# A change to a kernel

A Trainium2 kernel in raw Bass for eight cores. Each change is traced through the code before it is run; then its result is given, and at the end why.

## The inputs

From the reference program:

~~~python
D_MODEL = 1024
BATCH = 1
SEQ = 512
DEPTH = 1
MLA_HEADS = 8
MLA_NOPE = 64
MLA_ROPE = 32
MLA_V = 64
MLA_Q_RANK = 384
MLA_KV_RANK = 256
RET_HEADS = 4
RET_DK = 64
RET_DV = 128
RET_CHUNK = 128
FF_DIM = 2816
Q_BLOCK = 128
ROPE_BASE = 10000.0
NORM_EPS = 1e-6
GN_EPS = 1e-6
IN_SIZES = (MLA_Q_RANK, MLA_KV_RANK, MLA_ROPE,
            RET_HEADS * RET_DK, RET_HEADS * RET_DK, RET_HEADS * RET_DV, RET_HEADS * RET_DV,
            D_MODEL, D_MODEL)
IN_WIDTH = sum(IN_SIZES)
kernel_name = "hybrid_mla_retention_gated_macaron"
_drawn_inputs = setup_inputs
def setup_inputs(seed: int = 0) -> dict:
    key = jax.random.key(seed)
    ks = jax.random.split(key, 24)
    f32 = jnp.float32
    def w(k, shape, fan_in):
        return jax.random.normal(k, (DEPTH,) + shape, f32) * (fan_in ** -0.5)
    def gain(k, n):
        return 1.0 + 0.02 * jax.random.normal(k, (DEPTH, n), f32)
    return {
        "x": jax.random.normal(ks[0], (BATCH, SEQ, D_MODEL), f32),
        "positions": jnp.broadcast_to(jnp.arange(SEQ, dtype=jnp.int32), (BATCH, SEQ)),
        "ffn1_pre_w": gain(ks[1], D_MODEL),
        "ffn1_w1": w(ks[2], (D_MODEL, 2 * FF_DIM), D_MODEL),
        "ffn1_w2": w(ks[3], (FF_DIM, D_MODEL), FF_DIM),
        "ffn1_post_w": gain(ks[4], D_MODEL),
        "mix_pre_w": gain(ks[5], D_MODEL),
        "w_in": w(ks[6], (D_MODEL, IN_WIDTH), D_MODEL),
        "mla_q_norm_w": gain(ks[7], MLA_Q_RANK),
        "mla_w_uq": w(ks[8], (MLA_Q_RANK, MLA_HEADS * (MLA_NOPE + MLA_ROPE)), MLA_Q_RANK),
        "mla_kv_norm_w": gain(ks[9], MLA_KV_RANK),
        "mla_w_ukv": w(ks[10], (MLA_KV_RANK, MLA_HEADS * (MLA_NOPE + MLA_V)), MLA_KV_RANK),
        "ret_gn_w": gain(ks[11], RET_HEADS * RET_DV),
        "w_branch_mla": w(ks[12], (MLA_HEADS * MLA_V, D_MODEL), MLA_HEADS * MLA_V),
        "w_branch_ret": w(ks[13], (RET_HEADS * RET_DV, D_MODEL), RET_HEADS * RET_DV),
        "w_out": w(ks[14], (D_MODEL, D_MODEL), D_MODEL),
        "mix_post_w": gain(ks[15], D_MODEL),
        "ffn2_pre_w": gain(ks[16], D_MODEL),
        "ffn2_w1": w(ks[17], (D_MODEL, 2 * FF_DIM), D_MODEL),
        "ffn2_w2": w(ks[18], (FF_DIM, D_MODEL), FF_DIM),
        "ffn2_post_w": gain(ks[19], D_MODEL),
    }
def setup_inputs(seed=0):
    import zlib
    import numpy as np
    out = dict(_drawn_inputs(seed))
    spreads = {}
    factors = {'ffn1_post_w': 3.93,
     'mla_q_norm_w': 8.0,
     'mla_kv_norm_w': 8.0,
     'ret_gn_w': 32.568,
     'mix_post_w': 11.041,
     'ffn2_pre_w': 19.289,
     'ffn2_post_w': 34.744}
    for name, (base, spread) in spreads.items():
        noise = np.random.default_rng([zlib.crc32(name.encode()), seed]).standard_normal(out[name].shape)
        drawn = base * np.exp(spread * noise) if base else spread * noise
        out[name] = __import__('jax').numpy.asarray(drawn.astype(out[name].dtype))
    for name, factor in factors.items():
        out[name] = (out[name] * factor).astype(out[name].dtype)
    return out
~~~

## The kernel

This version passes the check below. Parts that the changes do not touch are left out, as marked.

~~~python
import math
import concourse.bass as bass
from concourse import mybir
F32 = mybir.dt.float32
F32R = mybir.dt.float32r
I32 = mybir.dt.int32
ACT = mybir.ActivationFunctionType
ALU = mybir.AluOpType
AX = mybir.AxisListType
CORES = 8
P = 128
D = 1024
KD = D // P
T = 512
TB = T // P
OWN = T // CORES
# ... lines 17 to 20 left out
QR, KVR = 384, 256
# ... lines 22 to 24 left out
RH, RDK, RDV = 4, 64, 128
# ... lines 26 to 28 left out
HALF = D // 2
HP = HEADS // 2
# ... lines 31 to 35 left out
RING = 4
HALVES = [slice(0, T // 2), slice(T // 2, T)]
KV_UNITS = ["ckv0", "ckv1", "kr", "rk0", "rk1", "rv0", "rv1", "rv2", "rv3", "kn", "v"]
UF1 = 0
UM = UF1 + W1_UNITS + W2_UNITS
U_END = UM + len(KV_UNITS)
UNIT_OF = {name: UM + i for i, name in enumerate(KV_UNITS)}
# ... lines 43 to 49 left out
LEFT = {"p1": "a11", "p2": "a12", "p3": "s4", "p4": "a22", "p5": "s1", "p6": "s2", "p7": "s3"}
# ... lines 51 to 55 left out
SUM_AT_STEP = {name: (e, i) for e, names in SUMS.items() for i, name in enumerate(names)}
WSLOTS, STAGES = 12, 4
LEAD_SUM, LEAD_HI, LEAD_LO = 11, 9, 8
KH = KD // 2
BLOCK = KH * P
# ... lines 61 to 67 stand in the diff
             for k0 in range(0, rows, step)]
_name, _k0, _rows, _width = OWN_UNITS.pop()
OWN_UNITS += [(_name, _k0 + r, 1, _width) for r in range(_rows)]
OWN_UNIT0 = {name: [u[0] for u in OWN_UNITS].index(name) for name, _, _, _ in OWN_PRODUCTS}
OWN_SIZE = 2048
RQ = RH * RDK
CQ0 = (QR + RQ) // 2
# ... lines 75 to 81 stand in the diff
TURN_OF = [SLOT_OF[:n + 1].count(SLOT_OF[n]) for n in range(len(OWN_UNITS))]
PRE1, POST1, PREM, CKV = 0, 1, 3, 5
# ... lines 84 to 90 left out
for _name, _n in (("pre1", KD), ("post1", KD), ("prem", KD), ("qn", NQ), ("kvn", NKV), ("gn", RH),
                  ("pre2", KD), ("eps", 1), ("eps4", 1), ("freq_m", 1), ("sign_m", 1),
                  ("freq_r", 1), ("sign_r", 1), ("half_pi", 1)):
    COLS[_name] = _at
# ... lines 95 to 103 stand in the diff
            ("bm1", 5, 0), ("mT0", 6, 1), ("h1T", 0, 1), ("mT1", 4, 1), ("wo0", 2, 1), ("wo1", 3, 1), ("ssm", 6, 1), ("h2T0", 7, 1), ("h2T1", 1, 1),
# ... lines 105 to 109 left out
READ = {name: sum(r for _, b, r in PRODUCTS[:i + 1] if b == bank) for i, (name, bank, _) in enumerate(PRODUCTS)}
READERS = {name: r for name, _, r in PRODUCTS}
# ... lines 112 to 122 left out
        step = 2.0 ** (-9 - 12 * i)
# ... lines 124 to 127 left out
def build(nc, x, pos, wf1, wfast, wkv, wown, cols, consts, rows, mask, decay, out):
    top = [-(-nc.sbuf_base // 128) * 128]
    def at(name, shape, dt, offset):
        return nc.alloc_sbuf_tensor_at(name, shape, dt, offset=offset)
# ... lines 132 to 135 left out
    raw_at = top[0]
# ... lines 137 to 146 left out
    xh = place("xh", [P, KD, T], F32R)
    xl = place("xl", [P, KD, T], F32R)
    fo = at("fo", [P, KD, T], F32, xh_at)
    sq = [place(f"sq{s}", [P, T], F32) for s in range(2)]
# ... lines 151 to 157 left out
    ones, ident, pair = cst[:, 0:P], cst[:, P:2 * P], cst[:, 2 * P:3 * P]
    gain = place("gain", [P, NCOLS], F32)
    rms = place("rms", [P, TB], F32)
    rcol = place("rcol", [P, TB], F32)
    rscol = place("rscol", [P, TB], F32)
    unread = place("unread", [P, 1], F32)
    (rown, rhalf, qss, qrms, qrec, cqfac, mrms, mrec, hrms, hrec, fss, frms, frec) = [
        place(n, [P, 1], F32) for n in ("rown rhalf qss qrms qrec cqfac mrms mrec hrms hrec fss frms frec").split()]
# ... lines 166 to 185 left out
    hres = at("hres", [P, KD, T], F32, u + 90112)
# ... lines 187 to 193 left out
    wring = [at(f"wring{i}", [P, OWN_SIZE], F32, a) for i, a in enumerate(slot_at)]
    hown = at("hown", [P, HP, 2, OWN], F32, u + 65536)
    ho = at("ho", [P, KD, OWN], F32, u + 67584)
    angle_abs = at("angle_abs", [P, 2, T], F32, u + 69632)
# ... lines 198 to 205 stand in the diff
    rkT = at("rkT", [P, 2, T], F32, u + 81920)
    cos_r = at("cos_r", [P, T], F32, u + 86016)
    sin_r = at("sin_r", [P, T], F32, u + 88064)
    kr = at("kr", [P, T], F32, u + 104448)
# ... lines 210 to 216 left out
    sm = at("sm", [P, HP, T], F32, u + 98304)
    pT = [at(f"pT{i}", [P, 2, TB, P], F32, a) for i, a in enumerate((u + 81920, u + 94208))]
# ... lines 219 to 226 stand in the diff
    oT = at("oT", [P, HP, OWN], F32, raw_at + 7168)
    mg = at("mg", [P, HALF], F32, raw_at + 8192)
# ... lines 229 to 234 left out
    h2T = at("h2T", [P, HP, 2, OWN], F32, xh_at + 26624)
    mp = at("mp", [P, HALF], F32, xh_at + 28672)
# ... lines 237 to 243 stand in the diff
        return gain[:, COLS[name]:COLS[name] + n]
    sems = ("blank_ready first0 first1 first2 first3 first_hi first_lo raw0 raw1 raw2 raw3 cols_landed cst_landed hi_ready "
            "lo_ready unit_used x0 x1 x2 x3 x4 x5 x6 x7 xh_ready xl_ready sq_ready acc_ready col_ready "
            "rms_ready rc_ready dg_ready bc_ready rsb_ready rscol_ready gs_ready silu_ready sgr_ready a_ready "
            "ah_ready al_ready f_copied fs_ready h_ready pos_landed preloaded half_done chain act_chain "
# ... lines 249 to 255 stand in the diff
    sems += [f"bank{b}_read" for b in range(8)] + [f"own{i}" for i in range(SLOTS + len(INPUT_SLOTS))]
    S = {n: nc.alloc_semaphore(n) for n in sems}
    def s3(e, lhs_hi, lhs_lo, rhs_hi, rhs_lo, dst, start, stop):
        e.matmul(dst, lhs_hi, rhs_hi, start=start, stop=False, skip_group_check=True)
        e.matmul(dst, lhs_hi, rhs_lo, start=False, stop=False, skip_group_check=True)
        return e.matmul(dst, lhs_lo, rhs_hi, start=False, stop=stop, skip_group_check=True)
    def bank_free(e, name):
        before = READ[name] - READERS[name]
        if before:
            e.wait_ge(S[f"bank{BANK[name]}_read"], before)
    def made(e, name):
        e.wait_ge(S["made"], MADE[name])
    def frees(ins, name):
        ins.then_inc(S[f"bank{BANK[name]}_read"], 1)
    def was_read(e, name):
        e.wait_ge(S[f"bank{BANK[name]}_read"], READ[name])
    def of(name, rows=slice(0, P), cols=slice(0, T)):
        return psum[rows, BANK[name], cols]
    A, B = slice(0, OWN), slice(OWN, P)
# ... lines 275 to 308 left out
        half, i = {"a21": (0, 0), "a22": (0, 1), "a11": (1, 0), "a12": (1, 1)}[kind]
# ... lines 310 to 316 left out
        dst = wsum[i % WSLOTS][:]
        for half in {"p5": (0,), "p6": (1,), "p7": (0, 1), "p3": (1,)}[p]:
# ... lines 319 to 343 left out
        src = wsum[i % WSLOTS][:] if (p, j) in SUM_AT_STEP else block_of(LEFT[p], j)[0]
# ... lines 345 to 371 left out
        src = normal_half(name) if name[0] == "b" else xcf[name][:]
# ... lines 373 to 377 left out
        src = normal_half(name) if name[0] == "b" else xcf[name][:]
        e.tensor_tensor(xcl[name][:], src, xch[name][:].bitcast(F32), ALU.subtract).then_inc(S["xcl_ready"], 1)
    def region(p, j):
        bank, half = {"p1": (6 + j % 2, 0), "p2": (6 + j % 2, 0), "p6": (j % 2, 1), "p7": (j % 2, 1),
                      "p3": (j % 2, 0), "p4": (2, 0), "p5": (5, 0)}[p]
# ... lines 383 to 388 left out
    def split_hi(e, n0):
        if n0 >= U_END:
            return
        e.wait_ge(S[f"raw{n0 % RING}"], 16 * (n0 // RING + 1))
        if n0 >= RING:
            e.wait_ge(S["unit_used"], n0 - RING + 1)
        if W1_UNITS <= n0 < W1_UNITS + RING:
            e.wait_ge(S["combo_used"], last_step((9, 8, 8, 11)[n0 - W1_UNITS]) + 1)
        e.activation(whi[n0 % RING][:], raw[n0 % RING][:], ACT.Copy).then_inc(S["hi_ready"], 1)
    def split_lo(e, n0):
        if n0 >= U_END:
            return
        e.wait_ge(S["hi_ready"], n0 + 1)
        if W1_UNITS <= n0 < W1_UNITS + RING:
            e.wait_ge(S["combo_used"], last_step((10, 7, 11, 10)[n0 - W1_UNITS]) + 1)
            e.wait_ge(S["combo_lo"], len(STEPS))
        e.tensor_tensor(wlo[n0 % RING][:], raw[n0 % RING][:], whi[n0 % RING][:].bitcast(F32),
                        ALU.subtract).then_inc(S["lo_ready"], 1)
    def tile(n0, k):
        return whi[n0 % RING][:, P * k:P * k + P], wlo[n0 % RING][:, P * k:P * k + P]
# ... lines 409 to 415 left out
    def square(e, n, i, src, cols=slice(0, T)):
        slots = 4 if n in BY_HALVES else 2
        if i >= slots:
            e.wait_ge(S["acc_ready"], AC0[n] + i - slots + 1)
        elif n:
            e.wait_ge(S["col_ready"], n - 1 if n == PREM + 1 else n)
        if i == 2 and n == PREM:
            e.wait_ge(S["al_ready"], NJ)
        e.activation(square_at(n, i)[:, cols], src, ACT.Square).then_inc(S["sq_ready"], 1)
# ... lines 425 to 429 left out
        src = square_at(n, i)[:, t]
# ... lines 431 to 433 left out
            e.tensor_copy(acc[:, t], src).then_inc(S["acc_ready"], 1)
        else:
            e.wait_ge(S["acc_ready"], AC0[n] + i)
            e.tensor_tensor(acc[:, t], acc[:, t], src, ALU.add).then_inc(S["acc_ready"], 1)
    def sum_columns(e, n):
        if n:
            e.wait_ge(S["rms_ready"], n)
        last_sq = square_at(n, CHUNKS[n] - 1)
        sources = [acc, last_sq] if n in AS_IT_IS else [acc]
        e.wait_ge(S["acc_ready"], AC0[n + 1])
        for b in blocks_of(n):
            for i, src in enumerate(sources):
                if src is last_sq and b == blocks_of(n)[0]:
                    e.wait_ge(S["sq_ready"], SQ0[n + 1])
                mm = e.matmul(psum[:, COL, b:b + 1], src[:, P * b:P * b + P], ones[:, 0:1],
                              start=i == 0, stop=i == len(sources) - 1)
        mm.then_inc(S["col_ready"], 1)
    def root(e, n, width, halve=False):
        e.wait_ge(S["col_ready"], n + 1)
        if n:
            e.wait_ge(S["rc_ready"], n)
        c = slice(blocks_of(n)[0], blocks_of(n)[-1] + 1)
        e.activation(rms[:, c], psum[:, COL, c], ACT.Sqrt, bias=g("eps4" if halve else "eps"),
                     scale=(4.0 if halve else 1.0) / width).then_inc(S["rms_ready"], 1)
    def invert(e, n):
        e.wait_ge(S["rms_ready"], n + 1)
        if n:
            e.wait_ge(S["dg_ready"], n)
        c = slice(blocks_of(n)[0], blocks_of(n)[-1] + 1)
        e.reciprocal(rcol[:, c], rms[:, c]).then_inc(S["rc_ready"], 1)
        e.wait_ge(S["rc_ready"], n + 1)
        if n:
            e.wait_ge(S["bc_ready"], n)
        shape = [P, c.stop - c.start, P]
        e.tensor_tensor(dg[:, c, :], ident[:, None, :].broadcast_to(shape), rcol[:, c, None].broadcast_to(shape),
                        ALU.mult).then_inc(S["dg_ready"], 1)
    def broadcast(e, n):
        e.wait_ge(S["dg_ready"], n + 1)
        if n == PREM:
            e.wait_ge(S["fs_ready"], KD)
        elif n in (POST1, PREM + 1, CKV):
            e.wait_ge(S["rsb_ready"], {POST1: 1, PREM + 1: 2, CKV: 3}[n])
        b = SECOND if n == POST1 + 1 else BC
        t = tokens_of(n)
        e.matmul(psum[:, b, t], ones, dg[:].rearrange("p b t -> p (b t)")[:, t], start=True,
                 stop=True).then_inc(S["bc_ready"], 1)
# ... lines 480 to 485 left out
    def keep_rs(e, n):
        e.wait_ge(S["bc_ready"], n + 1)
        if n == PREM:
            e.wait_ge(S["al_ready"], NJ)
        t = tokens_of(n)
        e.activation(rsb[:, t], psum[:, BC, t], ACT.Copy).then_inc(S["rsb_ready"], 1)
    PRE = ("pre1", "prem")
    def entered(s, half, k):
        return k + 1 if s == 0 else KD + KD * half + k + 1
    def enter_act(e, s, k, half=0):
        t = HALVES[half] if s else slice(0, T)
        if s == 0:
            if k == 0:
                e.wait_ge(S["cols_landed"], 16)
            e.wait_ge(S[f"x{k}"], 16)
        else:
            e.wait_ge(S["h_ready"], KD * half + k + 1)
        e.activation((xh if s else xh0)[:, k, t], hres[:, k, t], ACT.Copy, scale=g(PRE[s], k)).then_inc(S["xh_ready"], 1)
        if s and half:
            square(e, PREM + 1, k, hres[:, k, t], t)
    def enter_dve(e, s, k, half=0):
        t = HALVES[half] if s else slice(0, T)
        e.wait_ge(S["xh_ready"], entered(s, half, k))
        e.scalar_tensor_tensor(out=(xl if s else xl0)[:, k, t], in0=hres[:, k, t], scalar=g(PRE[s], k),
                               in1=(xh if s else xh0)[:, k, t].bitcast(F32), op0=ALU.mult, op1=ALU.subtract).then_inc(S["xl_ready"], 1)
    def last_out(e, half):
        t = HALVES[half]
        src = psum[:, 5 - half, t]
        square(e, POST1 + half, KD - 1 if half == 0 else 0, src, t)
        e.activation(fo[:, KD - 1, t], src, ACT.Copy, scale=g("post1", KD - 1)).then_inc(S["f_copied"], 1)
# ... lines 516 to 522 stand in the diff
    with block as block:
        @block.sync
        def _(sp):
            load_piece(sp, 0)
            sp.dma_start(gain[:], cols).then_inc(S["cols_landed"], 16)
# ... lines 528 to 553 left out
            def own(n):
# ... lines 555 to 565 left out
                elif slot == LATENT_SLOT:
                    sp.wait_ge(S["cnl_ready"], NKV)
                    sp.wait_ge(S["rqT_ready"], 2)
                elif slot in RING_SLOTS[::2]:
                    made(sp, "v3")
                else:
# ... lines 572 to 588 stand in the diff
            for i in range(2):
                part = slice(QUARTER * i, QUARTER * (i + 1))
                sp.wait_ge(S["fin_ready"], i + 1)
                sp.dma_start(out[:, part], fin[:, part]).then_inc(S["out_landed"], 16)
            sp.wait_ge(S["out_landed"], 2 * 16)
        @block.tensor
        def _(pe):
            def first_units():
                for k in range(KD):
                    pe.wait_ge(S["lo_ready" if k % 2 else "first_lo"], k // 2 + 1)
                    pe.wait_ge(S["xl_ready"], entered(0, 0, k))
                    for c, dst in enumerate((0, 2, 1, 3)):
                        w = slice(P * c, P * c + P)
                        mm = s3(pe, piece(whi, k)[:, w], piece(wlo, k)[:, w], xh0[:, k, :], xl0[:, k, :],
# ... lines 603 to 629 stand in the diff
                for k in ks:
                    hi, lo = tile(n0, k)
                    mm = s3(pe, hi, lo, (xh if n0 >= UM else xh0)[:, k, :], (xl if n0 >= UM else xl0)[:, k, :],
                            dst, k == 0, k == KD - 1)
                if ks[-1] == KD - 1:
                    mm.then_inc(S["unit_used"], 1)
# ... lines 636 to 697 left out
            for half in range(2):
                t = HALVES[half]
                pe.wait_ge(S["sq_ready"], SQ0[POST1] + KD - 2 + half)
                for j, (n, k, last) in enumerate(tiles_of):
                    if k == 0:
                        pe.wait_ge(S["lo_ready"], n + 1)
                    hi, lo = tile(n, k)
# ... lines 705 to 713 left out
            def project(name, ks=range(KD)):
# ... lines 715 to 733 stand in the diff
                for b in range(TB):
                    if i == 0:
                        bank_free(pe, f"rvb{b}")
                    for kk in range(2):
                        k = 2 * i + kk
                        blk = slice(P * b, P * b + P)
                        w = slice(T * kk, T * kk + T)
# ... lines 741 to 780 stand in the diff
            for rows in (A, B):
                mm = pe.matmul(of("cqT", rows, slice(2 * P, 2 * P + OWN)), cqs[rows, RQ:CQ0], ident[rows, rows],
# ... lines 783 to 795 stand in the diff
                bank_free(pe, f"rs{i}")
# ... lines 797 to 959 left out
        def _(act):
# ... lines 961 to 1069 left out
            for m in range(2, KD - 1):
# ... lines 1071 to 1073 left out
                act.wait_ge(S["unit_used"], u0 + 3)
                f_out(m)
                split_hi(act, u0 + 6)
            preload(act, ACT.Sqrt)
# ... lines 1078 to 1105 stand in the diff
            act.wait_ge(S["rope_args"], 1)
            act.activation(cos_r[:], angle_abs[:, 1, :], ACT.Sin, bias=g("half_pi"), scale=-1.0).then_inc(S["sin_ready"], 1)
            act.activation(sin_r[:], angle[:, 1, :], ACT.Sin, scale=g("sign_r")).then_inc(S["sin_ready"], 1)
            act.wait_ge(S["ho_ready"], 2)
            act.activation(rope_m[64:96, :], angle_abs[64:96, 0, :], ACT.Sin, bias=g("half_pi", rows=slice(64, 96)),
                           scale=-1.0).then_inc(S["sin_ready"], 1)
            act.activation(rope_m[96:P, :], angle[96:P, 0, :], ACT.Sin,
                           scale=g("sign_m", rows=slice(96, P))).then_inc(S["sin_ready"], 1)
            for c in range(NKV):
                was_read(act, f"ckv{c}")
# ... lines 1116 to 1125 stand in the diff
            for rows, c in latents:
# ... lines 1127 to 1134 stand in the diff
            frees(ins, "cqrq")
            split_hi(act, UNIT_OF["kn"])
# ... lines 1137 to 1154 stand in the diff
            for i in range(HP):
# ... lines 1156 to 1158 left out
            was_read(act, "y")
# ... lines 1160 to 1166 stand in the diff
                frees(act.activation(vtok[:, b, :], of(f"v{b}"), ACT.Copy), f"v{b}")
            scale = 1.0 / math.sqrt(DQK)
# ... lines 1169 to 1228 left out
        def _(dve):
# ... lines 1230 to 1373 left out
            for half in range(2):
                t = HALVES[half]
                for k in range(KD + 2):
                    if k < KD:
                        if k == 0:
                            dve.wait_ge(S["bc_ready"], POST1 + half + 1)
                        dve.tensor_tensor(fo[:, k, t], fo[:, k, t], psum[:, (BC, SECOND)[half], t],
                                          ALU.mult).then_inc(S["fs_ready"], 1)
                    if k >= 2:
                        enter_dve(dve, 1, k - 2, half)
                    if k < KD:
                        if half == 0 and k == 0:
# ... lines 1386 to 1401 stand in the diff
            dve.wait_ge(S["ho_ready"], 2)
# ... lines 1403 to 1411 left out
            link(dve.tensor_tensor(av[0][64:96, :], of("kr", slice(96, P)), rope_m[96:P, :], ALU.mult))
            frees(dve.tensor_tensor(av[1][64:96, :], of("kr", slice(64, 96)), rope_m[64:96, :], ALU.mult), "kr")
# ... lines 1414 to 1416 left out
            def rotate(i):
                name = f"rk{i}"
                used(name)
                dve.wait_ge(S["cos_scaled"], 2)
                if i:
                    dve.wait_ge(S["rk_ready"], i)
                else:
                    dve.wait_ge(S["kr_ready"], 1)
                for q in range(4):
                    src, dst = slice(32 * (q ^ 1), 32 * (q ^ 1) + 32), slice(32 * q, 32 * q + 32)
                    ins = dve.tensor_tensor(av[0][dst, :], of(name, src), sin_r[src, :], ALU.mult)
                link(ins)
                frees(dve.tensor_tensor(av[1][:], of(name), cos_r[:], ALU.mult), name)
# ... lines 1430 to 1440 stand in the diff
            for c in range(NKV):
# ... lines 1442 to 1453 left out
            for q in range(4):
                src, dst = slice(32 * (q ^ 1), 32 * (q ^ 1) + 32), slice(32 * q, 32 * q + 32)
                ins = dve.tensor_tensor(part[dst], rq[src], sin_r[src, None, 0:OWN].broadcast_to([32, 2, OWN]), ALU.mult)
            link(ins)
            frees(dve.tensor_tensor(turned, rq, cos_r[:, None, 0:OWN].broadcast_to([P, 2, OWN]), ALU.mult), "cqT")
            was_read(dve, "cqT")
# ... lines 1460 to 1465 stand in the diff
                made(dve, f"rs{i}")
# ... lines 1467 to 1473 left out
            for i, src in enumerate((slice(96, P), slice(64, 96))):
                ins = dve.tensor_tensor(by_head[i], of("qT", src).rearrange("p (h t) -> p h t", h=HEADS),
# ... lines 1476 to 1489 left out
                                           in1=heads_of, op0=ALU.mult, op1=ALU.add), "y")
# ... lines 1491 to 1497 stand in the diff
            for b in range(2, TB):
# ... lines 1499 to 1505 left out
            scale = 1.0 / math.sqrt(DQK)
# ... lines 1507 to 1536 left out
                dve.tensor_tensor(mg[:, part], tm[:, part], tr[:, part], ALU.add).then_inc(S["merged"], 1)
# ... lines 1538 to 1586 left out
        def _(pool):
# ... lines 1588 to 1605 left out
            weight_sum(pool, *SUMS["pool"][2])
# ... lines 1607 to 1624 stand in the diff
            made(pool, "uq")
# ... lines 1626 to 1643 left out
        for part, (k0, n) in enumerate(zip(PART0, PART)):
# ... lines 1645 to 1655 left out
    w_in, uq, ukv = w["w_in"][0], w["mla_w_uq"][0], w["mla_w_ukv"][0]
    at = np.cumsum([0, QR, KVR, ROPE, RH * RDK, RH * RDK, RH * RDV, RH * RDV, D, D])
    half = ROPE // 2
# ... lines 1659 to 1674 left out
    own = {
        "cqrq": w_in[:, np.r_[at[0]:at[0] + CQ0, at[3]:at[4], at[0] + CQ0:at[1]]], "rg": w_in[:, at[6]:at[7]],
        "uq": uq[:, np.concatenate([DQK * h + head for h in range(HEADS)])],
        "gm": w_in[:, at[7]:at[8]], "gr": w_in[:, at[8]:at[9]],
        "br": w["w_branch_ret"][0], "bm": w["w_branch_mla"][0][by_pair], "wo": w["w_out"][0].reshape(KD, P, D)[BY_COLUMN].reshape(D, D),
        "w2": w2.reshape(2, NJ // 2, P, D).transpose(1, 0, 2, 3).reshape(FF, D),
    }
    for i, (c0, width) in enumerate(zip(W1_COL0, W1_COLS)):
# ... lines 1683 to 1685 left out
    for n, (name, k0, rows_in, width) in enumerate(OWN_UNITS):
        own_units[n, :, :rows_in * width] = tiles(own[name][P * k0:P * (k0 + rows_in)], [np.arange(width)])[0]
    cols = np.zeros((P, NCOLS), np.float32)
# ... lines 1689 to 1700 left out
    rows = np.stack([np.repeat(w[key][0].reshape(2, HALF), OWN, axis=0) for key in ("mix_post_w", "ffn2_post_w")], axis=1)
# ... lines 1702 to 1705 left out
    for core in range(CORES):
# ... lines 1707 to 1725 left out
~~~

## The check

Each version is built for the chip and then run in the instruction-level simulator with its race detector on. The run must end, and the outputs must be finite and agree with the reference within bounds. A version can fail by a data race, a semaphore race, a deadlock, NaN or inf, wrong values, a read of memory that it has not written, or a refusal by the build. The simulator fills memory that was never written with NaN and refuses most reads of bytes that still belong to an earlier tile. The race detector takes semaphore waits and drains, with what follows from them, as order. Queue order serves between TensorE's matmuls and transposes, except in the row-tile case below; on another engine it does not order a compute instruction's write after an earlier compute instruction's read, whatever the distance. It also counts as data races, when nothing orders them, two engines on one PSUM bank and 32-partition quadrant, reads included; two matmuls from different row tiles of one tiling mode into one bank and quadrant; and two Pool instructions in which different Q7 cores both read or both write the same 16 partitions, the cores being counted from each operand's start partition. A wait on an engine's compute instruction covers its earlier compute instructions. Most reads of SBUF or PSUM bytes last written under another tensor's name are refused, padding included.

## Change 1, to the kernel above

~~~diff
--- before.py
+++ after.py
@@ -61,7 +61,7 @@
 TH = T // 2
 W1_COLS = [512, 512, 384]
 W1_COL0 = [0, 512, 1024]
-OWN_PRODUCTS = ([("cqrq", KD, QR + RH * RDK, 2), ("rg", KD, RH * RDV, 4), ("gm", KD, D, 2), ("gr", KD, D, 2),
+OWN_PRODUCTS = ([("rg", KD, RH * RDV, 4), ("cqrq", KD, QR + RH * RDK, 2), ("gm", KD, D, 2), ("gr", KD, D, 2),
                  ("uq", NQ, HEADS * P, 2), ("br", 4, D, 2), ("bm", 4, D, 2), ("wo", KD, D, 2)]
                 + [(f"w1_{i}", KD, 4 * w, 1) for i, w in enumerate(W1_COLS)] + [("w2", NJ, D, 2)])
 OWN_UNITS = [(name, k0, min(step, rows - k0), width) for name, rows, width, step in OWN_PRODUCTS
@@ -75,7 +75,8 @@
 EARLY_SLOTS, SLOTS = 8, 15
 RING_SLOTS, LATENT_SLOT, KEY_SLOTS, INPUT_SLOTS = (8, 9, 10, 11), 12, (13, 14), (15, 16)
 EARLY_UNITS = [u[0] for u in OWN_UNITS].index("br")
-SLOT_ORDER = [12, 6, 7, 0, 1, 9, 11, 2, 3, 4, 5, 8, 10, 13, 14]
+GATES = [u[0] for u in OWN_UNITS].index("uq")
+SLOT_ORDER = [6, 7, 0, 1, 2, 3, 4, 5, 12, 9, 11, 8, 10, 13, 14]
 SLOT_OF = [INPUT_SLOTS[n - OWN_UNIT0["uq"]] if u[0] == "uq" else
            n % EARLY_SLOTS if n < EARLY_UNITS else SLOT_ORDER[(n - EARLY_UNITS) % SLOTS]
            for n, u in enumerate(OWN_UNITS)]
@@ -95,9 +96,9 @@
     _at += _n
 NCOLS = _at
 BY_UNIT = ["ckv0", "ckv1", "kr", "rk0", "rk1", "rvb0", "rvb1", "rvb2", "rvb3"]
-PRODUCTS = [("ckv0", 0, 1), ("ckv1", 1, 1), ("kr", 2, 1), ("rk0", 3, 1), ("rown", 5, 1), ("rk1", 4, 1), ("cqrq", 5, 1),
-            ("rg", 6, 1), ("cqss", 2, 1), ("rvb0", 0, 1), ("rvb1", 1, 1), ("rvb2", 2, 1), ("rvb3", 3, 1), ("cqT", 5, 1), ("gm", 4, 1),
-            ("gr", 6, 1), ("uq", 7, 1), ("rs0", 6, 1), ("rs1", 4, 1), ("qT", 5, 2), ("kn0", 0, 2), ("kn1", 1, 2),
+PRODUCTS = [("ckv0", 0, 1), ("ckv1", 1, 1), ("kr", 2, 1), ("rg", 3, 1), ("cqrq", 5, 1), ("rk0", 3, 1), ("rown", 7, 1),
+            ("gm", 6, 1), ("rk1", 4, 1), ("cqss", 2, 1), ("rvb0", 0, 1), ("rvb1", 1, 1), ("rvb2", 2, 1), ("rvb3", 3, 1),
+            ("cqT", 5, 1), ("gr", 4, 1), ("uq", 7, 1), ("rs0", 6, 1), ("rs1", 4, 1), ("qT", 5, 2), ("kn0", 0, 2), ("kn1", 1, 2),
             ("kn2", 2, 2), ("kn3", 3, 2), ("y", 2, 1), ("v0", 6, 1), ("v1", 7, 1), ("v2", 0, 1), ("v3", 1, 1),
             ("yT", 7, 1), ("s0", 5, 1), ("s1", 4, 1), ("s2", 2, 1), ("s3", 3, 1), ("br", 1, 1),
             ("pT0", 5, 1), ("pT1", 4, 1), ("pT2", 2, 1), ("o0", 6, 2), ("pT3", 3, 1), ("o1", 7, 2), ("bm0", 0, 0),
@@ -198,8 +199,8 @@
     h1tok = at("h1tok", [P, HALF], F32, u + 69632)
     cqs = at("cqs", [P, QR], F32, u + 71680)
     cqn = at("cqn", [P, NQ, OWN], F32, u + 73216)
-    qtok = at("qtok", [P, T], F32, u + 73984)
-    qf = at("qf", [P, HP, 2, OWN], F32, u + 76032)
+    tm = at("tm", [P, HALF], F32, u + 73984)
+    tr = at("tr", [P, HALF], F32, u + 76032)
     rq_pair = at("rq_pair", [P, 2, 2, OWN], F32, acc_at)
     sg = at("sg", [P, 2, RDV], F32, u + 78592)
     maskb = at("maskb", [P, T], F32, u + 79616)
@@ -219,8 +220,8 @@
     dec = at("dec", [P, RH, TB, OWN], F32, u + 106496)
     postm_row = at("postm_row", [P, HALF], F32, u + 110592)
     post2_row = at("post2_row", [P, HALF], F32, dg_at)
-    tm = at("tm", [P, HALF], F32, raw_at)
-    tr = at("tr", [P, HALF], F32, raw_at + 2048)
+    qtok = at("qtok", [P, T], F32, raw_at)
+    qf = at("qf", [P, HP, 2, OWN], F32, raw_at + 2048)
     yc = at("yc", [P, 2, RDV], F32, raw_at + 4096)
     yg = at("yg", [P, 2, RDV], F32, raw_at + 5120)
     yT = at("yT", [P, 2, 2, OWN], F32, raw_at + 6144)
@@ -237,7 +238,7 @@
     fin = at("fin", [P, HALF], F32, xh_at + 30720)
     assert u + 112768 <= nc.sbuf_usable_end, (u, nc.sbuf_usable_end)
     psum = nc.alloc_psum_tensor("psum", [P, 8, T], F32)
-    COL, BC, SECOND = 6, 7, 3
+    COL, BC, SECOND = 6, 7, 4
     def g(name, i=0, rows=slice(0, P)):
         return gain[rows, COLS[name] + i:COLS[name] + i + 1]
     def gains(name, n):
@@ -249,7 +250,7 @@
             "rope_args sin_ready cos_scaled cn_scaled cnh_ready cnl_ready kr_ready kr_spread rk_ready "
             "ho_ready made own_used mask_landed dec_landed postm_landed post2_landed out_landed cq_square "
             "cq_factor cqn_ready rqT_ready q_rope max_ready exp_ready inv_ready prob_ready y_root "
-            "yg_ready merged m_square h2_ready h2_square h2_factor f_square fin_ready xn_ready t_ready "
+            "yg_ready merged m_square h2_ready sg_ready h2_square h2_factor f_square fin_ready xn_ready t_ready "
             "xch_ready xcl_ready pool_sum dve_sum combo_hi combo_lo combo_used seed_p6 seed_p3 seed_p4 gate1_ready "
             "gate2_ready p5_kept sum_ready low_ready high_ready x_again").split()
     sems += [f"stage{i}{h}_landed" for i in range(STAGES) for h in range(2)]
@@ -516,7 +517,7 @@
     F_BANK = [4, 5, 0, 5, 4, 5, 4]
     def W1_BANK(j, up):
         return 4 + up if j == 2 else j % 2 + 2 * up
-    SUM_AT, CAST_AT = (1, 3), (4, 6)
+    CAST_AT = 3
     LAG = 2
     WARM_START = 28
     block = nc.Block()
@@ -572,17 +573,16 @@
                     sp.wait_ge(S["unit_used"], UNIT_OF["rv3"] + 1)
                 size = rows_in * width
                 sp.dma_start(wring[slot][:, 0:size], wown[n][:, 0:size]).then_inc(S[f"own{slot}"], 16)
-            before = {UM + RING: 4, UM + RING + 3: EARLY_SLOTS - 4}
-            early = iter(range(EARLY_SLOTS))
+            early = iter(range(GATES))
             for n in range(UM + RING, U_END):
-                for _ in range(before.get(n, 0)):
+                for _ in range({UM + RING: 4, UM + RING + 1: 2, UM + RING + 3: GATES - 6}.get(n, 0)):
                     own(next(early))
                 load(sp, wkv[n - UM], n)
             sp.dma_start(maskb[:], mask).then_inc(S["mask_landed"], 16)
             sp.wait_ge(S["sin_ready"], 4)
             sp.dma_start(dec[:], decay).then_inc(S["dec_landed"], 16)
             sp.dma_start(postm_row[:], rows[:, 0, :]).then_inc(S["postm_landed"], 16)
-            for n in range(EARLY_SLOTS, len(OWN_UNITS)):
+            for n in [*range(EARLY_UNITS, EARLY_UNITS + 4), *range(GATES, EARLY_UNITS), *range(EARLY_UNITS + 4, len(OWN_UNITS))]:
                 own(n)
                 if n == EARLY_UNITS:
                     sp.dma_start(post2_row[:], rows[:, 1, :]).then_inc(S["post2_landed"], 16)
@@ -603,27 +603,26 @@
                                 psum[:, dst, :], k == 0, k == KD - 1)
                     if k % 2:
                         mm.then_inc(S["unit_used"], 1)
-            def mixer_units(n0, banks):
-                for half in range(2):
-                    t = HALVES[half]
-                    lags = [LAG if half == 0 and c == 2 else 0 for c in range(len(banks))]
-                    for step in range(KD + max(lags)):
-                        if step < KD:
-                            pe.wait_ge(S["xl_ready"], entered(1, half, step))
-                        for c, dst in enumerate(banks):
-                            k = step - lags[c]
-                            if not 0 <= k < KD:
-                                continue
-                            if k == 0 and half == 0:
-                                pe.wait_ge(S["lo_ready"], n0 + c + 1)
-                            hi, lo = tile(n0 + c, k)
-                            mm = s3(pe, hi, lo, xh[:, k, t], xl[:, k, t], psum[:, dst, t], k == 0, k == KD - 1)
-                            if k == KD - 1 and half:
-                                mm.then_inc(S["unit_used"], 1)
-                        if step == SUM_AT[half]:
-                            sum_columns(pe, (POST1 + 1, PREM)[half])
-                        if step == CAST_AT[half]:
-                            broadcast(pe, (POST1 + 1, PREM)[half])
+            def mixer_half(half, n0, banks):
+                t = HALVES[half]
+                lags = [LAG if half == 0 and c == 2 else 0 for c in range(len(banks))]
+                for step in range(KD + max(lags)):
+                    if step < KD:
+                        pe.wait_ge(S["xl_ready"], entered(1, half, step))
+                    for c, dst in enumerate(banks):
+                        k = step - lags[c]
+                        if not 0 <= k < KD:
+                            continue
+                        if k == 0 and half == 0:
+                            pe.wait_ge(S["lo_ready"], n0 + c + 1)
+                        hi, lo = tile(n0 + c, k)
+                        mm = s3(pe, hi, lo, xh[:, k, t], xl[:, k, t], psum[:, dst, t], k == 0, k == KD - 1)
+                        if k == KD - 1 and half:
+                            mm.then_inc(S["unit_used"], 1)
+                    if half == 0 and step == 6:
+                        sum_columns(pe, POST1 + 1)
+                    if half and step == CAST_AT:
+                        broadcast(pe, PREM)
             def unit8(n0, dst, ks=range(KD)):
                 if ks[0] == 0:
                     pe.wait_ge(S["lo_ready"], n0 + 1)
@@ -715,19 +714,37 @@
                 if ks[0] == 0:
                     bank_free(pe, name)
                 unit8(UNIT_OF[name], of(name), ks)
-            mixer_units(UM, (0, 1, 2))
-            pe.wait_ge(S["fs_ready"], 2 * KD)
-            project("rk0", range(2))
-            sum_columns(pe, PREM + 1)
-            project("rk0", range(2, 5))
-            broadcast(pe, PREM + 1)
-            project("rk0", range(5, KD))
-            pe.wait_ge(S["f_copied"], KD + 1)
-            pe.wait_ge(S["rscol_ready"], 1)
-            pe.matmul(of("rown", cols=slice(0, 1)), pair[0:OWN, :], rscol[0:OWN, 0:1], start=True,
-                      stop=True).then_inc(S["made"], 1)
-            project("rk1")
-            sum_columns(pe, CKV)
+            def own_rows(name):
+                for n in range(OWN_UNIT0[name], len(OWN_UNITS)):
+                    unit, k0, rows_in, width = OWN_UNITS[n]
+                    if unit != name:
+                        return
+                    pe.wait_ge(S[f"own{SLOT_OF[n]}"], 16 * TURN_OF[n])
+                    for r in range(rows_in):
+                        yield k0 + r, wring[SLOT_OF[n]], r * width, r == rows_in - 1
+            def own_product(name, lhs, widths, between=None):
+                bank_free(pe, name)
+                total = OWN_PRODUCTS[[p[0] for p in OWN_PRODUCTS].index(name)][1]
+                for k, w, col, last in own_rows(name):
+                    for rows_out, c0, width in ((A, 0, widths[0]), (B, widths[0], widths[1])):
+                        mm = pe.matmul(of(name, rows_out, slice(0, width)), lhs(k), w[:, col + c0:col + c0 + width],
+                                       start=k == 0, stop=k == total - 1, skip_group_check=True)
+                    if last and k < total - 1:
+                        mm.then_inc(S["own_used"], 1)
+                        if between:
+                            between()
+                            between = None
+                mm.then_inc(S["made"], 1)
+            def turn(name, src, n):
+                for c in range(n):
+                    mm = pe.transpose(of(name, cols=slice(P * c, P * c + P)), src(c), ident)
+                return mm
+            def pair_sum(name, parts, ready, count):
+                bank_free(pe, name)
+                pe.wait_ge(S[ready], count)
+                for i, col in enumerate(parts):
+                    mm = pe.matmul(of(name, cols=slice(0, 1)), pair, col, start=i == 0, stop=i == len(parts) - 1)
+                mm.then_inc(S["made"], 1)
             def ret_values(i):
                 n0 = UNIT_OF[f"rv{i}"]
                 pe.wait_ge(S["lo_ready"], n0 + 1)
@@ -741,40 +758,30 @@
                         mm = s3(pe, xh[:, k, blk], xl[:, k, blk], whi[n0 % RING][:, w], wlo[n0 % RING][:, w],
                                 of(f"rvb{b}"), k == 0, k == KD - 1)
                 mm.then_inc(S["unit_used"], 1)
-            def own_rows(name):
-                for n in range(OWN_UNIT0[name], len(OWN_UNITS)):
-                    unit, k0, rows_in, width = OWN_UNITS[n]
-                    if unit != name:
-                        return
-                    pe.wait_ge(S[f"own{SLOT_OF[n]}"], 16 * TURN_OF[n])
-                    for r in range(rows_in):
-                        yield k0 + r, wring[SLOT_OF[n]], r * width, r == rows_in - 1
-            def own_product(name, lhs, widths):
-                bank_free(pe, name)
-                total = OWN_PRODUCTS[[p[0] for p in OWN_PRODUCTS].index(name)][1]
-                for k, w, col, last in own_rows(name):
-                    for rows_out, c0, width in ((A, 0, widths[0]), (B, widths[0], widths[1])):
-                        mm = pe.matmul(of(name, rows_out, slice(0, width)), lhs(k), w[:, col + c0:col + c0 + width],
-                                       start=k == 0, stop=k == total - 1, skip_group_check=True)
-                    if last and k < total - 1:
-                        mm.then_inc(S["own_used"], 1)
-                mm.then_inc(S["made"], 1)
-            def turn(name, src, n):
-                for c in range(n):
-                    mm = pe.transpose(of(name, cols=slice(P * c, P * c + P)), src(c), ident)
-                return mm
-            def pair_sum(name, parts, ready, count):
-                bank_free(pe, name)
-                pe.wait_ge(S[ready], count)
-                for i, col in enumerate(parts):
-                    mm = pe.matmul(of(name, cols=slice(0, 1)), pair, col, start=i == 0, stop=i == len(parts) - 1)
-                mm.then_inc(S["made"], 1)
-            pe.wait_ge(S["ho_ready"], 2)
+            mixer_half(0, UM, (0, 1, 2))
+            pe.wait_ge(S["ho_ready"], 1)
+            pe.wait_ge(S["f_copied"], KD + 1)
+            own_product("rg", lambda k: ho[:, k, :], (2 * RDV, 2 * RDV), lambda: broadcast(pe, POST1 + 1))
             own_product("cqrq", lambda k: ho[:, k, :], (CQ0, CQ0))
-            pe.wait_ge(S["rms_ready"], CKV + 1)
-            own_product("rg", lambda k: ho[:, k, :], (2 * RDV, 2 * RDV))
+            sum_columns(pe, PREM)
+            mixer_half(1, UM, (0, 1, 2))
+            sum_columns(pe, PREM + 1)
+            project("rk0", range(3))
+            broadcast(pe, PREM + 1)
+            project("rk0", range(3, KD))
+            pe.wait_ge(S["rscol_ready"], 1)
+            pe.wait_ge(S["rsb_ready"], 3)
+            pe.matmul(of("rown", cols=slice(0, 1)), pair[0:OWN, :], rscol[0:OWN, 0:1], start=True,
+                      stop=True).then_inc(S["made"], 1)
+            pe.wait_ge(S["rms_ready"], PREM + 2)
+            own_product("gm", lambda k: ho[:, k, :], (HALF, HALF))
+            pe.wait_ge(S["fs_ready"], 2 * KD)
+            project("rk1")
+            was_read(pe, "gm")
+            sum_columns(pe, CKV)
             pair_sum("cqss", [qss[:]], "cq_square", 2)
             ret_values(0)
+            was_read(pe, "rown")
             broadcast(pe, CKV)
             was_read(pe, "cqrq")
             turn("cqT", lambda c: cqs[:, P * c:P * c + P], 2)
@@ -783,13 +790,13 @@
                                start=True, stop=True, skip_group_check=True)
             mm.then_inc(S["made"], 1)
             ret_values(1)
-            own_product("gm", lambda k: ho[:, k, :], (HALF, HALF))
+            own_product("gr", lambda k: ho[:, k, :], (HALF, HALF))
             ret_values(2)
             ret_values(3)
-            own_product("gr", lambda k: ho[:, k, :], (HALF, HALF))
             pe.wait_ge(S["cqn_ready"], 1)
             pe.wait_ge(S["cn_scaled"], NKV)
             own_product("uq", lambda k: cqn[:, k, :], (T, T))
+            pe.wait_ge(S["rms_ready"], CKV + 1)
             pe.wait_ge(S["rqT_ready"], 2)
             pe.wait_ge(S["rk_ready"], 2)
             for i in range(2):
@@ -1078,28 +1085,27 @@
             act.wait_ge(S["half_done"], 1)
             last_out(act, 0)
             root(act, POST1, D, halve=True)
-            for half in range(2):
-                for k in range(KD):
-                    enter_act(act, 1, k, half)
-                    if half:
-                        if k == SUM_AT[1] + 2:
-                            root(act, PREM, D)
-                        if k == KD - 1:
-                            keep_rs(act, PREM)
-                        continue
-                    if k in (0, 1):
-                        split_hi(act, UM + 1 + k)
-                    if k == 3:
-                        act.wait_ge(S["unit_used"], UM)
-                        last_out(act, 1)
-                    if k == 7:
-                        split_hi(act, UM + 3)
-                    if k == 4:
-                        root(act, POST1 + 1, D, halve=True)
-                    for i in {4: (0, 1), 5: (2, 3), 6: (4, 5), 7: (6, 7)}.get(k, ()):
-                        square(act, PREM, i, hres[:, i, HALVES[0]], HALVES[0])
+            for k in range(KD):
+                enter_act(act, 1, k, 0)
+                if k in (0, 1):
+                    split_hi(act, UM + 1 + k)
+                if k == 3:
+                    act.wait_ge(S["unit_used"], UM)
+                    last_out(act, 1)
+            split_hi(act, UM + 3)
+            root(act, POST1 + 1, D, halve=True)
+            for i in range(KD):
+                square(act, PREM, i, hres[:, i, HALVES[0]], HALVES[0])
+            for k in range(KD):
+                enter_act(act, 1, k, 1)
+                if k == 2:
+                    made(act, "rg")
+                    frees(act.activation(sg[:].rearrange("p j d -> p (j d)"), of("rg", cols=slice(0, 2 * RDV)), ACT.Copy), "rg")
+                if k == 5:
+                    root(act, PREM, D)
+            keep_rs(act, PREM)
+            root(act, PREM + 1, D)
             split_hi(act, UNIT_OF["rk1"])
-            root(act, PREM + 1, D)
             keep_rs(act, PREM + 1)
             split_hi(act, UNIT_OF["rv0"])
             split_hi(act, UNIT_OF["rv1"])
@@ -1116,10 +1122,8 @@
                 square(act, CKV, c, cf[:, c, :])
             split_hi(act, UNIT_OF["rv2"])
             made(act, "rown")
-            act.activation(rhalf[:], of("rown", cols=slice(0, 1)), ACT.Copy, scale=0.5)
+            act.activation(rhalf[:], of("rown", cols=slice(0, 1)), ACT.Copy, scale=0.5).then_inc(S["act_chain"], 1)
             frees(act.activation(rown[:], of("rown", cols=slice(0, 1)), ACT.Copy), "rown")
-            split_hi(act, UNIT_OF["rv3"])
-            root(act, CKV, KVR)
             made(act, "cqrq")
             was_read(act, "rown")
             latents = ((A, slice(0, CQ0)), (B, slice(RQ, CQ0)))
@@ -1127,8 +1131,13 @@
                 act.activation(sq[1][rows, c], of("cqrq", rows, c), ACT.Square, scale=rown[rows, :],
                                accum_out=qss[rows, :]).then_inc(S["cq_square"], 1)
             act.activation(cqs[B, 0:RQ], of("cqrq", B, slice(0, RQ)), ACT.Copy)
+            made(act, "gm")
+            act.wait_ge(S["act_chain"], 1)
+            frees(act.activation(tm[:], of("gm"), ACT.Tanh, scale=rhalf[:]), "gm")
+            root(act, CKV, KVR)
             made(act, "cqss")
             frees(act.activation(qrms[:], of("cqss", cols=slice(0, 1)), ACT.Sqrt, bias=g("eps"), scale=1.0 / QR), "cqss")
+            split_hi(act, UNIT_OF["rv3"])
             act.wait_ge(S["cq_factor"], 1)
             for rows, c in latents:
                 ins = act.activation(cqs[rows, c], of("cqrq", rows, c), ACT.Copy, scale=cqfac[rows, :])
@@ -1137,18 +1146,14 @@
             for c in range(NKV):
                 act.wait_ge(S["cn_scaled"], c + 1)
                 act.activation(cnh[:, c, :], cf[:, c, :], ACT.Copy, scale=g("kvn", c)).then_inc(S["cnh_ready"], 1)
-            made(act, "rg")
-            frees(act.activation(sg[:].rearrange("p j d -> p (j d)"), of("rg", cols=slice(0, 2 * RDV)), ACT.Silu,
-                                 scale=rown[:]), "rg")
             split_hi(act, UNIT_OF["v"])
-            made(act, "gm")
-            act.wait_ge(S["lo_ready"], U_END)
-            frees(act.activation(tm[:], of("gm"), ACT.Tanh, scale=rhalf[:]), "gm")
+            was_read(act, "rg")
+            act.activation(sg[:], sg[:], ACT.Silu, scale=rown[:]).then_inc(S["sg_ready"], 1)
+            made(act, "gr")
+            frees(act.activation(tr[:], of("gr"), ACT.Tanh, scale=rhalf[:]), "gr")
             act.wait_ge(S["unit_used"], UNIT_OF["rv3"] + 1)
             for b in range(TB):
                 frees(act.activation(rv[:, b, :], of(f"rvb{b}"), ACT.Copy, scale=rscol[:, b:b + 1]), f"rvb{b}")
-            made(act, "gr")
-            frees(act.activation(tr[:], of("gr"), ACT.Tanh, scale=rhalf[:]), "gr")
             made(act, "qT")
             frees(act.activation(qf[0:NOPE, :, :, :].rearrange("p c h t -> p (c h t)"), of("qT", slice(0, NOPE)),
                                  ACT.Copy), "qT")
@@ -1160,7 +1165,7 @@
             for j in range(2):
                 act.activation(sq[0][:, RDV * j:RDV * j + RDV], yc[:, j, :], ACT.Square,
                                accum_out=yss[:, j:j + 1]).then_inc(S["act_chain"], 1)
-            act.wait_ge(S["act_chain"], 2)
+            act.wait_ge(S["act_chain"], 3)
             act.activation(yrms[:], yss[:], ACT.Sqrt, bias=g("eps"), scale=1.0 / RDV).then_inc(S["y_root"], 1)
             for b in range(2):
                 made(act, f"v{b}")
@@ -1386,16 +1391,19 @@
                             dve.wait_ge(S["x_again"], 16)
                         dve.wait_ge(S["fs_ready"], KD * half + k + 1)
                         dve.tensor_tensor(hres[:, k, t], hres[:, k, t], fo[:, k, t], ALU.add).then_inc(S["h_ready"], 1)
-                    if half == 0 and k == 4:
+                    if half == 0 and k in (2, 3):
+                        split_lo(dve, UM + k - 1)
+                    if half == 0 and k == 6:
                         accumulate(dve, POST1 + 1, 0)
-                    if half and k == CAST_AT[1] + 1:
+                    if half and k == 7:
                         invert(dve, PREM)
-                    if half == 0 and k == 5:
-                        invert(dve, POST1 + 1)
+                if half == 0:
+                    invert(dve, POST1 + 1)
+                    split_lo(dve, UM + 3)
             invert(dve, PREM + 1)
+            dve.tensor_copy(rscol[:], rcol[:]).then_inc(S["rscol_ready"], 1)
             dve.scalar_tensor_tensor(out=angle_abs[:], in0=angle[:], scalar=-1.0, in1=angle[:], op0=ALU.mult,
                                      op1=ALU.max).then_inc(S["rope_args"], 1)
-            dve.tensor_copy(rscol[:], rcol[:]).then_inc(S["rscol_ready"], 1)
             def used(name):
                 dve.wait_ge(S["unit_used"], UNIT_OF[name] + 1)
             dve.wait_ge(S["rsb_ready"], 3)
@@ -1430,11 +1438,11 @@
                 was_read(dve, name)
                 dve.tensor_tensor(rkT[:, i, :], av[1][:], av[0][:], ALU.add).then_inc(S["rk_ready"], 1)
             rotate(0)
-            rotate(1)
-            invert(dve, CKV)
             was_read(dve, "cqss")
             link(dve.reciprocal(qrec[:], qrms[:]))
             dve.tensor_tensor(cqfac[:], qrec[:], rown[:], ALU.mult).then_inc(S["cq_factor"], 1)
+            invert(dve, CKV)
+            rotate(1)
             for c in range(NKV):
                 dve.wait_ge(S["bc_ready"], CKV + 1)
                 dve.tensor_tensor(cf[:, c, :], cf[:, c, :], psum[:, BC, :], ALU.mult).then_inc(S["cn_scaled"], 1)
@@ -1460,6 +1468,7 @@
             for hh, r in enumerate((A, B)):
                 dve.tensor_tensor(rq_pair[r, :, hh, :], turned[r], part[r], ALU.add).then_inc(S["rqT_ready"], 1)
             made(dve, "uq")
+            dve.wait_ge(S["lo_ready"], U_END)
             frees(dve.tensor_copy(qtok[:], of("uq")), "uq")
             dve.wait_ge(S["dec_landed"], 16)
             for i in range(2):
@@ -1491,7 +1500,7 @@
             dve.wait_ge(S["y_root"], 1)
             link(dve.reciprocal(yrec[:], yrms[:]))
             was_read(dve, "y")
-            was_read(dve, "rg")
+            dve.wait_ge(S["sg_ready"], 1)
             for j in range(2):
                 dve.scalar_tensor_tensor(out=yg[:, j, :], in0=yc[:, j, :], scalar=yrec[:, j:j + 1], in1=sg[:, j, :],
                                          op0=ALU.mult, op1=ALU.mult).then_inc(S["yg_ready"], 1)
@@ -1607,18 +1616,14 @@
             scaled(5)
             for name in SUMS["pool"][3:]:
                 weight_sum(pool, *name)
-            split_lo(pool, UM + 1)
-            split_lo(pool, UM + 2)
+            pool.wait_ge(S["h_ready"], KD)
+            pool.wait_ge(S["unit_used"], UM)
+            pool.tensor_tensor(ho[:], hres[:, :, 0:OWN], gains("prem", KD)[:, :, None].broadcast_to([P, KD, OWN]),
+                               ALU.mult).then_inc(S["ho_ready"], 1)
             for k in range(2 * KD):
                 accumulate(pool, PREM + k // KD, k % KD)
-                if k == KD - 1:
-                    pool.wait_ge(S["lo_ready"], UM + 3)
-                    split_lo(pool, UM + 3)
-            pool.wait_ge(S["h_ready"], 2 * KD)
             pool.tensor_copy(hown[:].rearrange("p c h t -> p h c t"),
                              hres[:, :, 0:OWN].rearrange("p (h c) t -> p h c t", h=2)).then_inc(S["ho_ready"], 1)
-            pool.tensor_tensor(ho[:], hres[:, :, 0:OWN], gains("prem", KD)[:, :, None].broadcast_to([P, KD, OWN]),
-                               ALU.mult).then_inc(S["ho_ready"], 1)
             for n in range(UM + 4, U_END):
                 split_lo(pool, n)
             pool.wait_ge(S["lo_ready"], U_END)
~~~

### Trace

1. Hunks in order.
   - `OWN_PRODUCTS`: rg before cqrq.
   - `GATES` added; `SLOT_ORDER` now starts 6, 7, 0, 1.
   - `PRODUCTS`: rg in bank 3, rown in 7, gm in 6, gr in 4.
   - tm and tr trade places with qtok and qf.
   - `SECOND` goes from 3 to 4; `sg_ready` is new; `SUM_AT` goes.
   - SP: 14 early own loads, then 16..19, then 14, 15, then the rest.
   - PE: `mixer_half`, rg and cqrq between the halves, gm before rk1, new bank waits.
   - ACT: rg copied raw into sg, Silu later in place; tanh of gm earlier; root(CKV) after it; `act_chain` counts 3.
   - DVE: takes `split_lo` of UM+1..UM+3; invert(CKV) before rotate(1); qtok waits `lo_ready`.
   - Pool: ho moves before the accumulates, hown stays after them.

2. Unit numbers: rg 0-1, cqrq 2-5, gm 6-9, gr 10-13, uq 14-15, br 16-17, bm 18-19, wo 20-23. `GATES` = 14 and `EARLY_UNITS` = 16. Slots: rg 0,1; cqrq 2-5; gm 6,7,0,1; gr 2-5; uq 15,16; br 6,7; bm 0,1; wo 2-5; unit 24 takes slot 12. PE consumes rg, cqrq, gm, gr, uq, which is list order. The order of `made` increments on PE is rg, cqrq, rown, gm, cqss, cqT, gr, uq, the same as in `PRODUCTS`.

3. Does the second-half broadcast in bank 4 meet last_out(1), which reads bank 5-1 = 4? PE waits `f_copied` KD+1 = 9 before rg, and the broadcast comes inside rg. Later rk1 takes bank 4 after `pe.wait_ge(S["fs_ready"], 2 * KD)`. Both ends are ordered.

4. Bank 6 holds `COL` and gm. gm starts after `rms_ready` PREM+2 = 5, so root(PREM+1) has read. sum_columns(CKV) follows `was_read(pe, "gm")`, and rs0 follows `rms_ready` 6. Bank 7: rown waits `rsb_ready` 3, the CKV broadcast waits for rown's read, and uq waits `cn_scaled`. Bank 3: rk0's `bank_free` waits for ACT's copy of rg. No collision here.

5. Can the mixer halves deadlock? sum_columns(POST1+1) at step 6 needs DVE's accumulate at k = 6, whose square comes from ACT after k = 3. root then lets invert(POST1+1) run after DVE's half 0, and rg's `between` receives `dg_ready` 3. In half 1, ACT's k = 2 needs rg, which PE finishes before half 1. root(PREM) follows k = 5, DVE inverts at k = 7, and PE broadcasts at step 3. The chain advances.

6. `lo_ready` now rises from DVE for UM+1..UM+3 and from Pool from UM+4. Pool reaches UM+4 only after PREM+1's squares, which ACT makes after `h_ready` values that DVE posts after split_lo(UM+3). The engines' increments are therefore ordered here. Who splits UM is in left-out lines.

7. sg: Silu waits `was_read(act, "rg")`, which covers the raw copy; DVE waits `sg_ready`. rhalf increments `act_chain` to 1 and both tanh ops follow a wait on it; yss then makes 3. qtok in the raw area waits `lo_ready` U_END, and qf follows qT, which follows qtok. Earlier occupants of the new tm and tr bytes are not printed.

8. ho is read by PE after `ho_ready` 1, now its own increment; it needs tokens 0:64, all in half 0, covered by `h_ready` KD. rope_m waits for 2. These counts fit the new order.

9. SP's late loop: `own(n)` is followed by `if n == EARLY_UNITS: sp.dma_start(post2_row[:], rows[:, 1, :])`. `post2_row` is `at("post2_row", [P, HALF], F32, dg_at)`: 512 x 4 = 2048 bytes, exactly dg's 4 x 128 x 4. What holds this DMA until dg is dead? The DMA carries no wait of its own, only what own(16) waited for. Before the change, unit 16 had slot 12 = `LATENT_SLOT`, whose branch waits `cnl_ready` NKV and `rqT_ready` 2. Those follow `cn_scaled`, which follows `bc_ready` CKV+1, dg's last read.

10. Now unit 16 has slot 6. The printed LATENT branch no longer applies; unit 24 takes it, later. The prior user of slot 6 is unit 6, gm's first, so its release is `own_used` after gm's k = 1. The branch for this slot lies in the left-out lines, but freeing the slot requires only that use. SP's other earlier waits: `sin_ready` 4, given on ACT before ckv is even squared; the raw ring, where loading v (UM+10) reuses rv1's slot; and gr's loads, needing cqrq. None depends on invert(CKV) or broadcast(CKV).

11. Where is dg at that point? PE order is gm, rk1, sum_columns(CKV), cqss, ret_values(0), broadcast(CKV). ACT runs root(CKV) only after gm is complete. DVE then does invert(CKV), writing all four blocks of dg, and PE reads dg in broadcast(CKV). So gm's first unit is released before dg's last write and last read. SP can issue post2_row while both are still to come.

12. Could another wait put the DMA first for certain, at least? DVE's invert(CKV) waits only `rms_ready`, `dg_ready`, `rc_ready` and `bc_ready`, never `post2_landed`. The two writes are unordered in both directions, and so is PE's read. The Trainium skill on DMA says that the completion semaphore is the ordering an author has, and none is used here. If the DMA lands first, DVE also destroys the gain row; if it lands between, the broadcast reads foreign bytes.

13. The bank moves and the counts close. The moved `SLOT_ORDER` took away the latent wait that also guarded post2_row's load over dg. This conflict exists on the printed dependencies whatever the timing, so the expected first failure is a data race between the post2_row DMA and dg's CKV write or read. A foreign-name read is the alternative face of the same fault. The remaining doubt is the unprinted part of `own`.

Verdict before the run: it fails with a data race (chance of passing: 9 in 100).

### Result

The version failed with a data race.

~~~text
RaceCondition: Single-core race (core 0)
WRITE(sq1_66) without proper synchronization with prior op READ(sq1_66) which is DVE instruction #403, but this WRITE is only synchronized with DVE instructions through #402.
Prior Instruction I-6322 : DVE TensorCopy wait:S[col_ready]>=5 out=[dt.float32@acc_69_set:[[512, 128], [1, 512]]] in=[dt.float32@sq1_66_set:[[512, 128], [1, 512]]]  update:S[acc_ready]++1
Current Instruction I-5212 : ACT Activation wait:S[bank7_read]>=1 out=[dt.float32@sq1_66_set:[[512, 64], [1, 320]], dt.float32@qss_80_set:[[1, 64], [1, 1]]] in=[dt.float32@psum_set+2560:[[4096, 64], [1, 320]], 0, dt.float32@rown_78_set:[[1, 64], [1, 1]], 0] func=ActivationFunctionType.Square  update:S[cq_square]++1
~~~

## Trying a fix

ACT's cqrq latent Square, after `bank7_read` 1, writes `sq[1]`. DVE instruction #403, the TensorCopy from `sq[1]` into `acc` after `col_ready` 5, may still be reading it; ACT's waits reach only #402. That `col_ready` marks the CKV accumulate. The change moved `root(act, CKV, KVR)` behind the latents. Its `col_ready` 6 came from `sum_columns(CKV)`, which waits `acc_ready` `AC0[CKV + 1]`, so it had ordered the reuse. ACT must wait for that count; moving root back would undo the reordering. The same slip, a moved carrier of a wait, is in steps 9 to 11: `post2_row` is loaded after unit 16, now slot 6, while `dg` is live. Unit 24 takes `LATENT_SLOT`, whose waits follow dg's last read, so the load belongs there.

~~~diff
--- before.py
+++ after.py
@@ -585,5 +585,5 @@
             for n in [*range(EARLY_UNITS, EARLY_UNITS + 4), *range(GATES, EARLY_UNITS), *range(EARLY_UNITS + 4, len(OWN_UNITS))]:
                 own(n)
-                if n == EARLY_UNITS:
+                if SLOT_OF[n] == LATENT_SLOT and TURN_OF[n] == 1:
                     sp.dma_start(post2_row[:], rows[:, 1, :]).then_inc(S["post2_landed"], 16)
             for i in range(2):
@@ -1127,4 +1127,5 @@
             made(act, "cqrq")
             was_read(act, "rown")
+            act.wait_ge(S["acc_ready"], AC0[CKV + 1])
             latents = ((A, slice(0, CQ0)), (B, slice(RQ, CQ0)))
             for rows, c in latents:
~~~

The `acc_ready` wait covers DVE's copy directly. Its accumulate is likely before `rotate(0)` and needs nothing that ACT makes after the latents, so no cycle should appear. The row load then follows `cnl_ready` NKV and `rqT_ready` 2, hence dg's last read, and still happens once. The remaining risk is a further hidden fault: earlier owners of the bytes of `sg`, `tm` and `tr`, or release branches of `own` that are not printed. Chance of passing: 66 in 100.

The patched version passed the check.

The run passed with both hunks together; neither was tried alone, and nothing ran on a chip. The `acc_ready` wait cures the reported race: it puts ACT's write of `sq[1]` after DVE's copy from it. The later `post2_row` load agrees with step 9, yet no run reported that conflict. "ACT must wait for that count" is too strong: other scratch than `sq[1]` would do. The forecast guessed where DVE's accumulate stands, in left-out lines.

## Why change 1 failed

By the rule of the check, and the Trainium skill's overview, engines run independently unless a semaphore joins them, so a buffer that one engine reads may be rewritten by another only where waits or drains, with what follows from them, order the write after the read. Before the change the moved root's `col_ready` wait did this for `sq[1]`. On a chip a late DVE could sum the query squares into CKV's norm and give wrong values; not run.

The trace in hindsight. The forecast was right, but by a wrong cause. Step 11 came nearest: "ACT runs root(CKV) only after gm is complete" is true, yet it was used only for dg. The moved root's wait, which protected `sq[1]`, was never listed. The prediction in step 13 is false: "the expected first failure is a data race between the post2_row DMA and dg's CKV write or read". Its "moved `SLOT_ORDER` took away the latent wait" is sound on the printed branch. Step 10 rested on unprinted branches of `own`. The message neither confirms nor refutes the post2_row race. The patched version does not have it on the printed lines: its DMA follows the load of unit 24 and the waits of `LATENT_SLOT`.

To carry over. When a call that contains a wait is moved later on an engine, list every access between its old and new place and check which of them, such as the write of `sq[1]`, that wait had ordered after another engine's access.
